# A change to a kernel

A Trainium2 kernel in Tile. Each change is traced through the code before it is run; then its result is given, and at the end why.

## The inputs

From the reference program:

~~~python
D_MODEL = 2048
BATCH = 1
SEQ = 512
DEPTH = 1
ATTN_WIDTH = D_MODEL // 2
ATTN_HEAD_DIM = 128
ATTN_HEADS = ATTN_WIDTH // ATTN_HEAD_DIM
DILATED_BRANCHES = ((128, 1), (512, 4), (2048, 16))
ROPE_THETA = 500000.0
ROPE_DIM = ATTN_HEAD_DIM // 4
HG_WIDTH = D_MODEL - ATTN_WIDTH
HG_EXPAND = 128
HG_HEADS = HG_WIDTH // HG_EXPAND
HG_CHUNK = 64
MIX_WIDTH = ATTN_WIDTH + HG_WIDTH
IN_COLS = 3 * ATTN_WIDTH + 4 * HG_WIDTH
D_FF = 4 * D_MODEL
N_MOD = 6
EPS = 1e-6
kernel_name = 'hybrid_dilated_attn_hgrn2_block'
_drawn_inputs = setup_inputs
def setup_inputs(seed: int = 0) -> dict:
    key = jax.random.key(seed)
    ks = jax.random.split(key, 20)
    f32 = jnp.float32
    nrm = lambda k, shape, scale: jax.random.normal(k, shape, f32) * scale
    gain = lambda k, shape: 1.0 + 0.05 * jax.random.normal(k, shape, f32)
    x = jax.random.normal(ks[0], (BATCH, SEQ, D_MODEL), f32)
    c = jax.random.normal(ks[1], (BATCH, D_MODEL), f32)
    positions = (jnp.arange(SEQ, dtype=jnp.int32)[None, :]
                 + jax.random.randint(ks[2], (BATCH, 1), 0, 4096, dtype=jnp.int32))
    return {
        'x': x,
        'c': c,
        'positions': positions,
        'norm1_w': gain(ks[3], (DEPTH, D_MODEL)),
        'w_ada': nrm(ks[4], (DEPTH, D_MODEL, N_MOD * D_MODEL), 0.5 * D_MODEL ** -0.5),
        'b_ada': nrm(ks[5], (DEPTH, N_MOD * D_MODEL), 0.02),
        'w_in': nrm(ks[6], (DEPTH, D_MODEL, IN_COLS), D_MODEL ** -0.5),
        'q_norm_w': gain(ks[7], (DEPTH, ATTN_HEAD_DIM)),
        'k_norm_w': gain(ks[8], (DEPTH, ATTN_HEAD_DIM)),
        'attn_out_norm_w': gain(ks[9], (DEPTH, ATTN_WIDTH)),
        'hg_lb_logits': nrm(ks[10], (DEPTH + 1, HG_WIDTH), 0.5),
        'hg_norm_w': gain(ks[11], (DEPTH, HG_EXPAND)),
        'w_out': nrm(ks[12], (DEPTH, MIX_WIDTH, D_MODEL), MIX_WIDTH ** -0.5),
        'norm2_w': gain(ks[13], (DEPTH, D_MODEL)),
        'w_ff1': nrm(ks[14], (DEPTH, D_MODEL, D_FF), D_MODEL ** -0.5),
        'w_ff2': nrm(ks[15], (DEPTH, D_FF, D_MODEL), D_FF ** -0.5),
    }
def setup_inputs(seed=0):
    import zlib
    import numpy as np
    out = dict(_drawn_inputs(seed))
    spreads = {}
    factors = {'norm1_w': 4.863,
     'q_norm_w': 8.0,
     'k_norm_w': 8.0,
     'attn_out_norm_w': 31.162,
     'hg_lb_logits': 7.483,
     'hg_norm_w': 7.366,
     'norm2_w': 8.0}
    for name, (base, spread) in spreads.items():
        noise = np.random.default_rng([zlib.crc32(name.encode()), seed]).standard_normal(out[name].shape)
        drawn = base * np.exp(spread * noise) if base else spread * noise
        out[name] = __import__('jax').numpy.asarray(drawn.astype(out[name].dtype))
    for name, factor in factors.items():
        out[name] = (out[name] * factor).astype(out[name].dtype)
    return out
~~~

## The kernel

This version passes the check below. Parts that the changes do not touch are left out, as marked.

~~~python
from contextlib import ExitStack
import concourse.bass as bass
import concourse.tile as tile
from concourse import mybir
from concourse._compat import with_exitstack
from concourse.masks import make_identity
F32 = mybir.dt.float32
F32R = mybir.dt.float32r
I32 = mybir.dt.int32
AF = mybir.ActivationFunctionType
ALU = mybir.AluOpType
AX = mybir.AxisListType
P = 128
D = 2048
S = 512
NK = D // P
NT = S // P
AH = 8
HH = 8
DH = 128
FF = 4 * D
EPS = 1e-6
MAGIC = 12582912.0
# ... lines 24 to 27 left out
NLEV = 6
QS = float(DH) ** -0.5
def _split(nc, pool, src, n=512, eng=None):
    hi = pool.tile([P, 512], F32R, name="whi", tag="whi")[:, 0:n]
    lo = pool.tile([P, 512], F32R, name="wlo", tag="wlo")[:, 0:n]
    nc.scalar.copy(hi, src)
    (eng or nc.vector).tensor_tensor(lo, src, hi.bitcast(F32), op=ALU.subtract)
    return hi, lo
@with_exitstack
def hybrid_block(ctx, tc, x, c, positions, norm1_w, w_ada, b_ada, w_in, q_norm_w, k_norm_w,
# ... lines 38 to 48 left out
    const = ctx.enter_context(tc.tile_pool(name="const", bufs=1))
    pw = ctx.enter_context(ExitStack())
    wr = pw.enter_context(tc.tile_pool(name="wr", bufs=4))
    pa = ctx.enter_context(ExitStack())
    ca = pa.enter_context(tc.tile_pool(name="ca", bufs=1))
    dr = ctx.enter_context(tc.tile_pool(name="dr", bufs=1, space=bass.MemoryType.DRAM))
    ps = ctx.enter_context(tc.tile_pool(name="ps", bufs=4, space=bass.MemoryType.PSUM))
    def bank(name, tag="bg"):
        return ps.tile([P, 512], F32, name=name, tag=tag)
    ident = const.tile([P, P], F32, name="ident")
    make_identity(nc, ident)
    mhalf = const.tile([P, 32], F32, name="mhalf")
    pool.memset(mhalf, -0.5)
    crow = ca.tile([P, P], F32, name="crow", tag="rows")
# ... lines 63 to 67 left out
    n1c = const.tile([P, NK], F32, name="n1c")
    dve.tensor_copy(n1c, ps_c[:, NK:2 * NK])
    bcol = const.tile([P, 96], F32, name="bcol")
    dve.tensor_copy(bcol, ps_c[:, 2 * NK:P])
    sc = const.tile([P, NK], F32, name="sc")
    sig_ready = act.activation(sc, ps_c[:, 0:NK], AF.Sigmoid)
    sc_ready = dve.tensor_tensor(sc, ps_c[:, 0:NK], sc, op=ALU.mult)
    rows = ca.tile([P, P], F32, name="rows", tag="rows")
    pool.memset(rows, 0.0)
    posi = ca.tile([NT, P], I32, name="posi")
# ... lines 78 to 82 left out
    cols = const.tile([P, 48], F32, name="cols")
    n2c, aoc, hgc, posc = cols[:, 0:16], cols[:, 16:24], cols[:, 40:41], cols[:, 44:48]
    rw = ca.tile([P, 2, 32], F32, name="rw")
    wcol = ca.tile([P, 2], F32, name="wcol")
# ... lines 87 to 90 left out
    lnc_sb = ca.tile([P, 512], F32, name="lnc_sb")
    pool.dma_start(lnc_sb, lnc)
    hgm = ca.tile([P, NLEV, 32], F32, name="hgm")
    pool.dma_start(hgm, hgmask.rearrange("p (l t) -> p l t", t=32))
    ifq = ca.tile([P, 16], F32, name="ifq")
    pool.dma_start(ifq, inv_freq.broadcast_to([P, 16]))
    def gemv(view, vec, col0, n=512, early=False):
        accs = [(work("acc") if early else gv.tile([P, 512], F32, name="acc"))[:, 0:n] for _ in range(2)]
        nk = 512 // n
        for k0 in range(0, NK, nk):
            raw = spare.pop(0) if early and spare else slot("araw") if early else gv.tile([P, 512], F32, name="araw", bufs=4)
# ... lines 102 to 111 left out
    def run_all(g):
        for _ in g:
            pass
        return gemv.acc
    def to_cols(accs, dst):
        nb = accs[0].shape[1] // P
        parts = 1 if nb == 4 else 2
# ... lines 119 to 129 left out
    g1c = const.tile([P, NK], F32, name="g1c")
    s1c = const.tile([P, NK], F32, name="s1c")
    g2c = const.tile([P, NK], F32, name="g2c")
    s2c = const.tile([P, NK], F32, name="s2c")
    gcol = const.tile([P, NK], F32, name="gcol")
    def mod_cols(kind, b, dst, nw, n=512, early=False):
        for _ in gemv(ada_v, sc, kind * D + b * n, n, early):
            yield
        nb = n // P
        d = dst[:, b * nb:(b + 1) * nb]
        yield from to_cols(gemv.acc, d)
        dve.tensor_tensor(d, d, bcol[:, kind * NK + b * nb:kind * NK + (b + 1) * nb], op=ALU.add)
        if nw is not None:
            mod_cols.last = dve.scalar_tensor_tensor(d, d, 1.0, nw[:, b * nb:(b + 1) * nb], op0=ALU.add, op1=ALU.mult)
        yield
    def mod_rows(kind, dst):
        col = gcol
        for b in range(4):
            yield from mod_cols(kind, b, col, None)
        yield
        pr = bank("pr")
        pe.transpose(pr[0:NK, 0:P], col, ident)
        row = work("row")
        act.copy(row[0:NK, 0:P], pr[0:NK, 0:P])
        nc.sync.dma_start(dst.rearrange("o (r p) -> (o r) p", p=P), row[0:NK, 0:P])
        yield
    def load_w(view, k0, c0, n=512, eng=None, ahead=True, raws=None):
        with tc.high_priority() if ahead else ExitStack():
            raw = wr.tile([P, 2, n], F32, name="wraw", tag="raw", bufs=4)
            nc.sync.dma_start(raw, view[:, k0:k0 + 2, c0:c0 + n])
            if raws is not None:
                raws[:] = [raw[:, 0], raw[:, 1]]
            return [_split(nc, wr, raw[:, j], n, eng if j else None) for j in range(2)]
    def tok_mm(banks, hi, lo, whi, wlo, first, last):
        for ti in range(NT):
            ts = slice(ti * P, (ti + 1) * P)
            pe.matmul(banks[ti], lhsT=hi[:, ts], rhs=whi, start=first, stop=False)
            pe.matmul(banks[ti], lhsT=hi[:, ts], rhs=wlo, start=False, stop=False)
            pe.matmul(banks[ti], lhsT=lo[:, ts], rhs=whi, start=False, stop=last)
    def ch_mm(banks, hi, lo, whi, wlo, first, last):
        for j in range(len(banks)):
            js = slice(j * P, (j + 1) * P)
            pe.matmul(banks[j], lhsT=whi[:, js], rhs=hi, start=first, stop=False)
            pe.matmul(banks[j], lhsT=whi[:, js], rhs=lo, start=False, stop=False)
            pe.matmul(banks[j], lhsT=wlo[:, js], rhs=hi, start=False, stop=last)
    def rstd_of(dst, ss, n, inv_n):
        dve.tensor_scalar(dst, ss, inv_n, EPS, op0=ALU.mult, op1=ALU.add)
        pool.tensor_tensor(dst, dst, mhalf[:, 0:n], op=ALU.pow)
    io = pa.enter_context(tc.tile_pool(name="io", bufs=30))
    pk = ctx.enter_context(ExitStack())
    gv = pk.enter_context(tc.tile_pool(name="gv", bufs=2))
    wk = pk.enter_context(tc.tile_pool(name="wk", bufs=8))
    atp = pk.enter_context(tc.tile_pool(name="atp", bufs=1))
    sm = pk.enter_context(tc.tile_pool(name="sm", bufs=4))
    edge = ctx.enter_context(tc.tile_pool(name="edge", bufs=1, side="right"))
    edge.tile([P, 24], F32, name="edge_pad")
    ph = ctx.enter_context(ExitStack())
    hp = ph.enter_context(tc.tile_pool(name="hp", bufs=1, side="right"))
    def slot(name, dt=F32):
        return io.tile([P, 512], dt, name=name, tag="io")
    def work(name, dt=F32):
        return wk.tile([P, 512], dt, name=name, tag="wk")
    def pair(i):
        return [hp.tile([P, S], F32R, name=f"{c}{i}", tag=f"{c}{i}") for c in ("hi", "lo")]
    def split_to(hl, src):
        act.copy(hl[0], src)
        dve.tensor_tensor(hl[1], src, hl[0].bitcast(F32), op=ALU.subtract)
# ... lines 197 to 200 left out
    for _ in range(8):
        next(first_scale)
    xs = [[slot("xs") for _ in range(4)] for _ in range(NT)]
    ssx = sm.tile([P, NT, 4], F32, name="ssx", bufs=1)
    rx = sm.tile([P, NT], F32, name="rx", bufs=1)
    for q in range(4):
        for ti in range(NT):
            nc.sync.dma_start(xs[ti][q], x_t[:, ti, q * 512:(q + 1) * 512])
    for q in range(4):
        for ti in range(NT):
# ... lines 211 to 221 left out
    spare.extend(hp.tile([P, 512], F32, name="araw", tag=f"{c}{k}") for k in range(8, NK) for c in ("hi", "lo"))
    for _ in range(8):
        next(second_scale)
    xnT = []
    for q in range(4):
        for ti in range(NT):
# ... lines 228 to 231 left out
        for j in range(4):
# ... lines 233 to 237 left out
            xnT.append(t)
    def first_groups(c_f, c_q, before, after):
        bt = [bank("prj", tag="mm") for _ in range(4)]
        bc = [bank("prc") for _ in range(2)]
# ... lines 242 to 251 left out
    def scale_block(k0):
        if k0 == 0:
            run_all(second_scale)
        elif k0 < 14:
            run_all(mod_cols(1, k0 // 2 + 1, g1c, n1c, 256, True))
        for k in (k0, k0 + 1):
            scaled(k)
    def shift_start(k0):
        if k0 == 14:
            for _ in range(12):
                bg_step()
    shift_done, behind = set(), []
    def shift_gen(b):
        yield from mod_cols(0, b, s1c, None, 512, True)
        shift_done.add(b)
    def shift_block(k0):
        behind.extend((k0, k0 + 1))
        for _ in range(8):
            bg_step()
        while k0 == NK - 2 and len(shift_done) < 4:
            bg_step()
        for k in [k for k in behind if k // 4 in shift_done]:
            shifted(k)
            behind.remove(k)
    def scaled(k):
        for l, t in zip((hhi, hlo), pair(k)):
            l.append(t)
        act.activation(xnT[k], xnT[k], AF.Copy, scale=g1c[:, k:k + 1])
        act.copy(hhi[k], xnT[k])
        dve.tensor_tensor(hlo[k], xnT[k], hhi[k].bitcast(F32), op=ALU.subtract)
    def shifted(k):
        act.activation(hhi[k], xnT[k], AF.Identity, bias=s1c[:, k:k + 1])
        act.activation(xnT[k], xnT[k], AF.Identity, bias=s1c[:, k:k + 1])
        dve.tensor_tensor(hlo[k], xnT[k], hhi[k].bitcast(F32), op=ALU.subtract)
    bgw = []
    def bg_step():
        while bgw:
            try:
                return next(bgw[0])
            except StopIteration:
                bgw.pop(0)
    tasks = []
    def tick(n=1):
        for _ in range(n):
            while tasks:
                try:
                    next(tasks[0])
                    break
                except StopIteration:
                    tasks.pop(0)
    owed = [0.0]
    def project(c0, mm, rate=1.85, after=None):
        banks = [bank("prj", tag="mm") for _ in range(4)]
        for k0 in range(0, NK, 2):
# ... lines 306 to 319 left out
    def split_mix():
        if len(mixp) == NK or mix[korder[len(mixp)]] is None:
            return False
        mixp.append(pair(len(mixp)))
        split_to(mixp[-1], mix[korder[len(mixp) - 1]])
        return True
    def split_early(k):
        if k >= 8 and len(mixp) < k - 1:
            split_mix()
    def evac(banks, name):
        ts = []
        for ti in range(NT):
            t = slot(name)
            with tc.high_priority():
                act.copy(t, banks[ti])
            ts.append(t)
        return ts
    def qk_norm(ts, i, rs):
        for ti in range(NT):
            jk = wk.tile([P, 512], F32, name="jk", tag="ev", bufs=2)
# ... lines 340 to 344 left out
            r = sm.tile([P, 4, 4, 16], F32, name="rot", bufs=2)
# ... lines 346 to 355 left out
        if i == 1:
            for ti in range(NT):
                for h in range(4):
                    hs = slice(h * DH, (h + 1) * DH)
                    act.activation(ts[ti][:, hs], ts[ti][:, hs], AF.Copy, scale=rs[:, ti, h:h + 1])
                yield
    def qk(c0, name, i):
        ts = evac(project(c0, tok_mm), name)
        rs = sm.tile([P, NT, 4], F32, name=f"rs{i}", bufs=2)
        bgw.insert(0, qk_norm(ts, i, rs))
        return ts if i else (ts, rs)
    def attention(qr, ks, vs):
        qs, rsq = qr
        place = {3: (0, 0), 2: (1, 0), 0: (1, 384), 1: (2, 0)}
        def heads_t(h):
            tT = []
            for i, src in enumerate((qs, ks)):
                pt = bank("ptq")
                for ti in range(NT):
                    pe.transpose(pt[:, ti * P:(ti + 1) * P], src[ti][:, h * DH:(h + 1) * DH], ident)
                t = work("qT")
                act.activation(t, pt, AF.Copy, scale=wcol[:, i:i + 1])
                tT.append(t)
            return tT
        def scores(h, qT, kT):
            lsum = sm.tile([P, NT], F32, name="lsum")
            m = sm.tile([P, NT], F32, name="m")
            ps_s = [bank("pscore") for _ in range(3)]
            s_sb = [work("s_sb") for _ in range(3)]
            for ti in (3, 2, 0, 1):
                n = (ti + 1) * P
                b, o = place[ti]
                pe.matmul(ps_s[b][:, o:o + n], lhsT=qT[:, ti * P:(ti + 1) * P], rhs=kT[:, 0:n], start=True, stop=True)
            for ti in (3, 2, 0, 1):
                n = (ti + 1) * P
# ... lines 391 to 399 left out
        def weights_t(s_sb):
            p_sb = []
            for b, tis in enumerate(((3,), (2, 0), (1,))):
                pT = bank("pT")
                p_sb.append(work("p_sb"))
                for ti in tis:
                    o = place[ti][1]
                    for sj in range(ti + 1):
                        c = slice(o + sj * P, o + (sj + 1) * P)
                        pe.transpose(pT[:, c], s_sb[b][:, c], ident)
                n = 256 if b == 2 else 512
                act.copy(p_sb[b][:, 0:n], pT[:, 0:n])
            return p_sb
        def values(h, p_sb, lsum):
            hs = slice(h * DH, (h + 1) * DH)
            po = bank("po")
            for ti in range(NT):
                b, o = place[ti]
                for sj in range(ti + 1):
                    pe.matmul(po[:, ti * P:(ti + 1) * P], lhsT=p_sb[b][:, o + sj * P:o + (sj + 1) * P],
                              rhs=vs[sj][:, hs], start=sj == 0, stop=sj == ti)
            dve.reciprocal(lsum, lsum)
            for ti in range(NT):
                dve.tensor_scalar(qs[ti][:, hs], po[:, ti * P:(ti + 1) * P], lsum[:, ti:ti + 1], None, op0=ALU.mult)
# ... lines 424 to 438 left out
    def attention_out(aos):
        ssa = sm.tile([P, NT, 2], F32, name="ssa", bufs=1)
        ra = sm.tile([P, NT], F32, name="ra", bufs=1)
        for ti in range(NT):
            for u in range(2):
                jk = wk.tile([P, 512], F32, name="jk", tag="ev", bufs=2)
# ... lines 445 to 455 left out
    def to_mix(k, src, hs, wcol):
        pt = bank("ptm")
        for ti in range(NT):
            pe.transpose(pt[:, ti * P:(ti + 1) * P], src[ti][:, hs], ident)
        mix[k] = slot("mix")
        act.activation(mix[k], pt, AF.Identity, scale=wcol)
    at_bufs = []
    def forget(hd, src, f, bias=0.0):
        act.activation(f, src, AF.Sigmoid, bias=bias)
        dve.tensor_scalar(f, f, omlb[:, hd:hd + 1], lb[:, hd:hd + 1], op0=ALU.mult, op1=ALU.add)
    def hgrn_q(ht):
        qb = project(3072 + ht * 512, ch_mm)
        qs = []
        for h in range(4):
            q = slot("gq")
            with tc.high_priority():
                act.copy(q, qb[h])
            qs.append(q)
        for q in qs:
            sg = wk.tile([P, 512], F32, name="sg", tag="ev", bufs=2)
# ... lines 476 to 478 left out
        return qs
    def blocks32(dst, lhs, rhs):
        for b in range(16):
            r0 = (b % 4) * 32
            bs = slice(b * 32, b * 32 + 32)
            pe.matmul(dst[r0:r0 + 32, (b // 4) * 32:(b // 4) * 32 + 32], lhsT=lhs[:, bs], rhs=rhs[:, bs],
                      start=True, stop=True)
    def hgrn_head(h, f, q, vs, ss):
        hs = slice(h * DH, (h + 1) * DH)
        AT = at_bufs[h % 2]
        far_sb = atp.tile([P, 6, P], F32, name="far_sb")
# ... lines 490 to 492 left out
        near = sm.tile([P, 4, 32], F32, name="near", bufs=2)
        def level(L):
            with tc.high_priority(offset=400):
                return level_ops(L)
        def level_ops(L):
# ... lines 498 to 500 left out
            if L == 1:
                dve.tensor_copy(zv[:, :, 0], kv[:, :, 0])
            else:
                dve.tensor_tensor(zv[:, :, 0], kv[:, :, 0], sv[:, :, 0], op=ALU.mult)
            dve.tensor_tensor(zv[:, :, 1], qv[:, :, 1], pv[:, :, 1], op=ALU.mult)
            if L < 256:
                if L == 1:
                    pool.memset(Sx, 1.0)
                    dve.tensor_copy(sv[:, :, 0], pv[:, :, 1])
                else:
                    dve.tensor_tensor(sv[:, :, 0], sv[:, :, 0], pv[:, :, 1, L - 1:L].broadcast_to([P, n, L]), op=ALU.mult)
                dve.tensor_tensor(pv[:, :, 1], pv[:, :, 1], pv[:, :, 0, L - 1:L].broadcast_to([P, n, L]), op=ALU.mult)
            return z
        def masked(src, l0, nl):
            mt = work("mt")[:, 0:nl * P].rearrange("p (l b t) -> p l b t", l=nl, t=32)
            for l in range(nl):
                dve.tensor_tensor(mt[:, l], src[:, l], hgm[:, l0 + l:l0 + l + 1].broadcast_to([P, 4, 32]), op=ALU.mult)
            if nl == 4:
                dve.tensor_tensor(mt[:, 0:2], mt[:, 0:2], mt[:, 2:4], op=ALU.add)
            return mt
# ... lines 521 to 545 left out
        for b in range(8):
            r0 = (b % 2) * 64
            c0 = (b // 2) * 32
            pe.matmul(pC[r0:r0 + 32, c0:c0 + 32], lhsT=z[:, b * 64:b * 64 + 32], rhs=z[:, b * 64 + 32:b * 64 + 64],
                      start=True, stop=True)
        z = zn
        yield
        zn = level(128)
        for b in range(4):
            pe.matmul(pC[0:64, P + b * 64:P + 64 + b * 64], lhsT=z[:, b * P:b * P + 64],
                      rhs=z[:, b * P + 64:b * P + P], start=True, stop=True)
        p32 = pC.rearrange("p (b t) -> p b t", t=32)
        act.copy(AT[0:32, :, 32:64], p32[0:32, 0:4])
        act.copy(AT[64:96, :, 96:128], p32[64:96, 0:4])
        act.copy(AT[0:64, :, 64:128], pC.rearrange("p (b t) -> p b t", t=64)[0:64, 2:6])
        z = zn
        yield
        zn = level(256)
        pD = bank("pD")
        for u in range(2):
            pe.matmul(pD[:, u * P:(u + 1) * P], lhsT=z[:, u * 256:u * 256 + P], rhs=z[:, u * 256 + P:u * 256 + 2 * P],
                      start=True, stop=True)
        act.copy(far_sb[:, 0:2].rearrange("p b t -> p (b t)"), pD[:, 0:256])
        z = zn
        yield
        pE = bank("pE")
        for u in range(2):
            pe.matmul(pE[:, u * 256:(u + 1) * 256], lhsT=z[:, u * P:(u + 1) * P], rhs=z[:, 256:512], start=True, stop=True)
        act.copy(far_sb[:, 2:6].rearrange("p b t -> p (b t)"), pE)
        yield
        tile_of = {(i, i): AT[:, i] for i in range(4)}
        for i, at in enumerate(((0, 1), (2, 3), (0, 2), (0, 3), (1, 2), (1, 3))):
            tile_of[at] = far_sb[:, i]
        po = bank("pho")
        for ti in range(NT):
            for sj in range(ti + 1):
                pe.matmul(po[:, ti * P:(ti + 1) * P], lhsT=tile_of[(sj, ti)], rhs=vs[sj][:, hs],
                          start=sj == 0, stop=sj == ti)
        act.copy(f, po)
        for ti in range(NT):
            t = slice(ti * P, (ti + 1) * P)
            act.activation(q[:, t], f[:, t], AF.Square, accum_out=ss[:, h, ti:ti + 1])
        yield
    def hgrn(fs, qs, vs, rs):
        ss = sm.tile([P, 4, NT], F32, name="hss", bufs=2)
        for h in range(4):
            yield from hgrn_head(h, fs[h], qs[h], vs, ss)
        rstd_of(rs.rearrange("p t h -> p (t h)"), ss.rearrange("p t h -> p (t h)"), 16, 1.0 / DH)
    def hg_gate(ht):
        gb = project(6144 + ht * 512, tok_mm, after=split_early if ht else None)
        gs = []
        for ti in range(NT):
            g = slot("gg")
            with tc.high_priority():
                act.copy(g, gb[ti])
            gs.append(g)
        for g in gs:
            sg = wk.tile([P, 512], F32, name="sg", tag="ev", bufs=2)
# ... lines 604 to 607 left out
    def hg_out(ht, gs, os_, rs):
        for _ in range(3):
            yield
        for h in range(4):
            hs = slice(h * DH, (h + 1) * DH)
            for ti in range(NT):
                dve.scalar_tensor_tensor(gs[ti][:, hs], os_[h][:, ti * P:(ti + 1) * P], rs[:, h, ti:ti + 1],
                                         gs[ti][:, hs], op0=ALU.mult, op1=ALU.mult)
            yield
            to_mix(8 + ht * 4 + h, gs, hs, hgc)
    for b in range(4):
        bgw.append(shift_gen(b))
    later = []
    gate1 = dr.tile([1, D], F32, name="gate1")
    gate2 = dr.tile([1, D], F32, name="gate2")
    later.append(mod_rows(2, gate1))
    for b in range(4):
        later.append(mod_cols(4, b, g2c, n2c))
        later.append(mod_cols(3, b, s2c, None))
    for i in range(2):
        at = ca.tile([P, 4, P], F32, name=f"AT{i}")
        pool.memset(at, 0.0)
        at_bufs.append(at)
    def keep(banks, name, scale=1.0):
        ts = []
        for b in banks:
            t = slot(name)
            act.activation(t, b, AF.Copy, scale=scale)
            ts.append(t)
        return ts
    def shift_through(col0):
        yield from gemv(win_v, s1c, col0, early=col0 < 4096 + 512)
        col = sm.tile([P, 8], F32, name="scol", bufs=2)
        yield from to_cols(gemv.acc, col[:, 0:4])
        for h in range(4):
            if col0 == 3072:
                dve.tensor_scalar(col[:, 4 + h:5 + h], col[:, h:h + 1], QS, None, op0=ALU.mult)
                sg = wk.tile([P, 512], F32, name="sg", tag="ev", bufs=2)
                act.activation(sg, hq0[h], AF.Sigmoid, scale=1.0 / QS, bias=col[:, h:h + 1])
                dve.scalar_tensor_tensor(hq0[h], hq0[h], col[:, 4 + h:5 + h], sg, op0=ALU.add, op1=ALU.mult)
            else:
                f, hd = ((f0, h), (f1, 4 + h))[(col0 - 4096) // 512]
                forget(hd, f[h], f[h], col[:, h:h + 1])
# ... lines 651 to 655 left out
    with tc.issue_after(mod_cols.last.ins):
        posf = ca.tile([NT, P], F32, name="posf")
        dve.tensor_copy(posf, posi)
        ps_v = bank("ps_v")
        pe.transpose(ps_v[:, 0:P], rows, ident)
        pe.transpose(ps_v[:, P:P + NT], posf, ident[0:NT, 0:NT])
        dve.tensor_copy(cols[:, 0:41], ps_v[:, 0:41])
        dve.tensor_copy(posc, ps_v[:, P:P + NT])
        lbm = ca.tile([P, 8], F32, name="lbm")
        lbe = ca.tile([P, 16], F32, name="lbe")
        lb = ca.tile([P, 8], F32, name="lb")
        omlb = ca.tile([P, 8], F32, name="omlb")
# ... lines 668 to 676 left out
        rot_w = ca.tile([P, 2, 4, NT, 16], F32, name="rot_w")
# ... lines 678 to 680 left out
        for ti in range(NT):
# ... lines 682 to 684 left out
        for e in (20, 10, 0):
# ... lines 686 to 689 left out
            if e:
                dve.scalar_tensor_tensor(rem, k, -PI2 * u, rem, op0=ALU.mult, op1=ALU.add)
            turns.append((k, u))
        for part in (PI2_1, PI2_2, PI2_3):
            for k, u in turns:
# ... lines 695 to 715 left out
    hrs = [sm.tile([P, 4, NT], F32, name=f"hrs{i}", bufs=1) for i in range(2)]
# ... lines 717 to 719 left out
    bgw[:] = later
    tasks.append(hgrn(f0, hq0, hv0, hrs[0]))
    q0 = qk(0, "aq", 0)
    k0_ = qk(1024, "ak", 1)
    v0 = evac(project(2048, tok_mm), "av")
    tasks.append(attention(q0, k0_, v0))
    hq1 = hgrn_q(1)
    hv1 = evac(project(5120 + 512, tok_mm), "gi")
    tasks.append(hgrn(f1, hq1, hv1, hrs[1]))
    q1 = qk(512, "aq", 0)
    k1 = qk(1024 + 512, "ak", 1)
    v1 = evac(project(2048 + 512, tok_mm), "av")
    tasks.append(attention(q1, k1, v1))
    gs = hg_gate(0)
    tasks.append(hg_out(0, gs, f0, hrs[0]))
    tasks.append(attention_out((q0[0], q1[0])))
    gs = hg_gate(1)
    tasks.append(hg_out(1, gs, f1, hrs[1]))
    while bgw:
        bg_step()
    def project_out(q, rate, after):
        banks = [bank("prj", tag="bg" if q % 2 and i < 2 else "mm") for i in range(4)]
        for i0 in range(0, NK, 2):
            for j, (whi, wlo) in enumerate(load_w(wout_v, korder[i0], q * 512)):
                i = i0 + j
                while q == 0 and len(mixp) <= i:
                    if not split_mix():
                        tick()
                while q == 0 and split_mix():
                    pass
                tok_mm(banks, *mixp[i], whi, wlo, i == 0, i == NK - 1)
                tick()
                owed[0] += rate
                while owed[0] >= 1.0:
                    bg_step()
                    owed[0] -= 1.0
                after(i)
        return banks
    def nothing(i):
        pass
    banks = project_out(0, 0, nothing)
    while tasks:
        tick()
    pk.close()
    pa.close()
    up = pw.enter_context(tc.tile_pool(name="up", bufs=1))
    xr = pw.enter_context(tc.tile_pool(name="xr", bufs=4))
    up_ = ctx.enter_context(ExitStack())
    gp = up_.enter_context(tc.tile_pool(name="gp", bufs=1))
    x1p = up_.enter_context(tc.tile_pool(name="x1p", bufs=1))
    gv = up_.enter_context(tc.tile_pool(name="gv2", bufs=2))
    wk = gv
    gate1_bc = gp.tile([P, D], F32, name="gate1_bc", tag="gate")
    for q in range(4):
        qs_ = slice(q * 512, (q + 1) * 512)
        nc.sync.dma_start(gate1_bc[:, qs_], gate1[:, qs_].broadcast_to([P, 512]))
    bgw.append(mod_rows(5, gate2))
    x1 = [[x1p.tile([P, 512], F32, name=f"x1_{ti}_{q}") for q in range(4)] for ti in range(NT)]
    x1d = dr.tile([S, D], F32, name="x1d").rearrange("(t p) d -> p t d", p=P)
    ss2 = const.tile([P, NT, 4], F32, name="ss2")
    r2 = const.tile([P, NT], F32, name="r2")
    uT = [up.tile([P, S], F32, name=f"u{k}") for k in range(NK)]
    h2 = [None] * NK
    def x1_transposed(q, tag):
        yield
        yield
        for j in range(4):
            k = q * 4 + j
            pt = bank("pt2", tag=tag)
            for ti in range(NT):
                pe.transpose(pt[:, ti * P:(ti + 1) * P], x1[ti][q][:, j * P:(j + 1) * P], ident)
            act.activation(uT[k], pt, AF.Copy, scale=g2c[:, k:k + 1])
            yield
    def u_split(k):
        if k < 12:
            h2[k] = pair(k)
            split_to(h2[k], uT[k])
    def residual(q, banks):
        qs_ = slice(q * 512, (q + 1) * 512)
        with tc.high_priority():
            for ti in range(NT):
                dve.tensor_tensor(x1[ti][q], banks[ti], gate1_bc[:, qs_], op=ALU.mult)
        for ti in range(NT):
            t = x1[ti][q]
            dve.tensor_tensor(t, t, xin[ti], op=ALU.add)
            act.activation(xin[ti], t, AF.Square, accum_out=ss2[:, ti, q:q + 1])
            pool.dma_start(x1d[:, ti, qs_], t)
    for q in range(4):
        xin = []
        for ti in range(NT):
            t = xr.tile([P, 512], F32, name="xin", tag="x")
            act.dma_start(t, x_t[:, ti, q * 512:(q + 1) * 512])
            xin.append(t)
        if q:
            banks = project_out(q, 1.7, u_split if q == 3 else nothing)
        residual(q, banks)
        tasks.append(x1_transposed(q, "bg" if q < 3 else "mm"))
    while bgw:
        bg_step()
    dve.tensor_reduce(r2, ss2, axis=AX.X, op=ALU.add)
    rstd_of(r2, r2, NT, 1.0 / D)
    def first_hidden():
        banks = [bank("f1") for _ in range(4)]
        accs = [gv.tile([P, 512], F32, name="acc") for _ in range(2)]
        rbc = gv.tile([P, 512], F32, name="rbc", bufs=1)
        raws = []
        for k0 in range(0, NK, 2):
            for j, (whi, wlo) in enumerate(load_w(ff1_v, k0, 0, 512, None, raws=raws)):
# ... lines 828 to 832 left out
                if k < 2:
                    dve.tensor_scalar(accs[k], raws[j], s2c[:, k:k + 1], None, op0=ALU.mult)
                else:
                    dve.scalar_tensor_tensor(accs[k % 2], raws[j], s2c[:, k:k + 1], accs[k % 2], op0=ALU.mult, op1=ALU.add)
                if 2 <= k < 8:
                    tick()
                if k == 8:
                    pr = bank("prow", tag="mm")
                    for ti in range(NT):
                        pe.transpose(pr[:, ti * P:(ti + 1) * P], r2[:, ti:ti + 1].broadcast_to([P, P]), ident)
                    act.copy(rbc, pr)
                if k >= 8:
                    for i in range((k - 8) * 2, (k - 8) * 2 + 2):
                        if i <= k:
                            h2_finish(i, rbc)
        bias = sm2
        run_all(to_cols(accs, bias))
        for j in range(4):
            r = xr.tile([P, 512], F32, name="relu", tag="x")
            dve.tensor_tensor(r, banks[j], rbc, op=ALU.mult)
            act.activation(r, r, AF.Relu, bias=bias[:, j:j + 1])
            yield r
    def h2_finish(k, rbc):
        dve.tensor_tensor(uT[k], uT[k], rbc, op=ALU.mult)
        act.activation(h2[k][0], uT[k], AF.Identity, bias=s2c[:, k:k + 1])
        act.activation(uT[k], uT[k], AF.Identity, bias=s2c[:, k:k + 1])
        dve.tensor_tensor(h2[k][1], uT[k], h2[k][0].bitcast(F32), op=ALU.subtract)
    def hidden(g):
        banks = [bank("f1", tag="mm" if g % 2 else "bg") for _ in range(4)]
        for k0 in range(0, NK, 2):
            for j, (whi, wlo) in enumerate(load_w(ff1_v, k0, g * 512)):
                k = k0 + j
                ch_mm(banks, *h2[k], whi, wlo, k == 0, k == NK - 1)
                if k >= 4:
                    tick()
        for j in range(4):
            r = xr.tile([P, 512], F32, name="relu", tag="x")
            act.activation(r, banks[j], AF.Relu)
            yield r
    NG = FF // 512
    FORMS = 7
    PLAIN = 4
    KG = 4
    def forms_in_dram(name, n):
        return [dr.tile([n * FORMS * P, 512], F32, name=f"{name}_{c}d").rearrange("(g i p) n -> g i p n", i=FORMS, p=P)
                for c in ("hi", "lo")]
    fparts, hparts = forms_in_dram("f", NG), forms_in_dram("h", KG)
    def make_forms(fs, dst, g, stage):
        a21, a11, a22, a12, s1, s2, s4 = (fs[:, i] for i in range(FORMS))
        dve.tensor_tensor(s1, a21, a22, op=ALU.add)
        dve.tensor_tensor(a21, a11, a21, op=ALU.subtract)
        dve.tensor_tensor(s2, s1, a11, op=ALU.subtract)
        dve.tensor_tensor(s4, a12, s2, op=ALU.subtract)
        yield
        for a, b in ((0, 2), (2, 4), (4, 6), (6, 7)):
            hi, lo = (stage()[:, 0:b - a] for _ in range(2))
            act.copy(hi, fs[:, a:b])
            dve.tensor_tensor(lo, fs[:, a:b], hi.bitcast(F32), op=ALU.subtract)
            for d, t in zip(dst, (hi, lo)):
                pool.dma_start(d[g, a:b].rearrange("i p n -> p i n"), t.rearrange("p i a t -> p i (a t)").bitcast(F32))
            yield
    def block(fs, j):
        return fs[:, j % 2 * 2:j % 2 * 2 + 2, j // 2]
    def halves(t):
        return t.rearrange("p (s t) -> p s t", t=256)
    def plain_forms():
        return stg.tile([P, FORMS, 2, 256], F32, name="fs", bufs=1)
    def plain_stage():
        return stg.tile([P, 2, 2, 256], F32R, name="part", bufs=7)
    def input_forms(u):
        fs = plain_forms()
        for j in range(4):
            act.copy(block(fs, j), halves(uT[4 * u + j]))
        yield
        yield from make_forms(fs, hparts, u, plain_stage)
    sm2 = const.tile([P, 4], F32, name="f1bias")
    st_ = ctx.enter_context(ExitStack())
    for g in range(PLAIN):
        rs = list(hidden(g) if g else first_hidden())
        if g == 0:
            up_.close()
            stg = st_.enter_context(tc.tile_pool(name="stg", bufs=1, reuse_waits="tile"))
        fs = plain_forms()
        for j, r in enumerate(rs):
            dve.tensor_tensor(block(fs, j), halves(r), halves(r), op=ALU.mult)
        for _ in make_forms(fs, fparts, g, plain_stage):
            pass
        if g == 0:
            tasks.extend(input_forms(u) for u in range(KG))
    while tasks:
        tick()
    st_.close()
    pw.close()
    ph.close()
    s_ = {}
    pools = {}
    for n, b in (("raw12", 4), ("spl3", 1), ("s15", 1), ("raw22", 4), ("spl1", 1), ("spl2", 1), ("s67", 1), ("raw21", 4),
                 ("fs2", 1), ("stA", 3), ("raw11", 4), ("spl0", 1), ("stB", 1), ("fp", 4)):
        pools[n] = ctx.enter_context(tc.tile_pool(name=n, bufs=b, reuse_waits="tile"))
        if n[0:2] in ("s1", "s6"):
            for i in n[1:3]:
                for t in range(2):
                    s_[int(i), t] = pools[n].tile([P, 512], F32, name=f"s{i}{t}")
    res_ = ctx.enter_context(ExitStack())
    res = res_.enter_context(tc.tile_pool(name="res", bufs=1, side="right", reuse_waits="tile"))
# ... lines 938 to 940 left out
    NC = NG // KG
    kept = {}
    def operand(src, c, i):
        def load(t, d, g):
            n = t.shape[1]
            pool.dma_start(t.rearrange("p g a t -> p g (a t)").bitcast(F32),
                           d[g:g + n, slot_of[i]].rearrange("g p n -> p g n"))
            return t
        if src is hparts and i in (4, 2):
            if i not in kept:
                kept[i] = [load(res.tile([P, KG, 2, 256], F32R, name=f"R{n}{i}"), d, 0) for d, n in zip(src, "hl")]
            return [[t[:, u] for u in range(KG)] for t in kept[i]]
        out_ = [[], []]
        for h in range(0, KG, 2):
            for o, d, n in zip(out_, src, "hl"):
                t = load(pools["fp"].tile([P, 2, 2, 256], F32R, name=f"F{n}"), d, KG * c + h)
                o.extend(t[:, u] for u in range(2))
        return out_
    def weights(view, g0, c0, order):
        w = {}
        second = ((1, 1), (0, 1)) if order[1] == 3 else ((0, 1), (1, 1))
        with tc.high_priority():
            for e, n in ((0, 0), *second, (1, 0)):
                for u in range(KG):
                    w[u, e, n] = raw = pools[f"raw{e + 1}{n + 1}"].tile([P, 2, 512], F32, name="raw2")
                    nc.sync.dma_start(raw, view[:, g0 + u, e, :, c0 + n * 512:c0 + (n + 1) * 512])
        return w
    split_done = []
    def sum_of(dst, a, b, first):
        with tc.issue_after(split_done[7].ins) if first else ExitStack():
            dve.tensor_tensor(dst, a, b, op=ALU.subtract)
    def part(i, u, w, first):
        b11, b12, b21, b22 = (w[u, e, n] for e in range(2) for n in range(2))
        if i == 5:
            sum_of(b11, b12, b11, first)
        if i == 6:
            sum_of(b11, b22, b11, first)
        if i == 7:
            sum_of(b12, b22, b12, first)
        if i == 4:
            sum_of(b11, b11, b21, first)
        src = {1: b11, 5: b11, 6: b11, 4: b11, 7: b12, 2: b21, 3: b22}[i]
        hi = pools[f"spl{u}"].tile([P, 2, 512], F32R, name="vhi")
        lo = pools[f"spl{u}"].tile([P, 2, 512], F32R, name="vlo")
        act.copy(hi, src)
        split_done.append(dve.tensor_tensor(lo, src, hi.bitcast(F32), op=ALU.subtract))
        return hi, lo
    def product(i, src, c, w, tag, by_tile, first, early):
        banks = [bank("f2", tag=tag) for _ in range(2)]
        fh, fl = operand(src, c, i)
        def mm(u, whi, wlo, ts_):
            for a in range(2):
                for t in ts_:
                    ts = slice(t * P, (t + 1) * P)
                    first, end = u + a == 0, u + a == KG
                    pe.matmul(banks[t], lhsT=fh[u][:, a, ts], rhs=whi[:, a], start=first, stop=False)
                    pe.matmul(banks[t], lhsT=fh[u][:, a, ts], rhs=wlo[:, a], start=False, stop=False)
                    pe.matmul(banks[t], lhsT=fl[u][:, a, ts], rhs=whi[:, a], start=False, stop=end)
        if by_tile:
            ws = [part(i, u, w, first) for u in range(KG)]
            for t in range(2):
                for u in range(KG):
                    mm(u, *ws[u], (t,))
        else:
            for u in range(KG):
                with tc.high_priority() if early else ExitStack():
                    ws = part(i, u, w, first)
                mm(u, *ws, range(2))
                tick()
        return banks
    staged = [0]
    def stage():
        staged[0] += 1
        return pools["stB" if staged[0] % 4 == 0 else "stA"].tile([P, 2, 2, 256], F32R, name="part2")
    def turn(b, n):
        fs = pools["fs2"].tile([P, FORMS, 2, 256], F32, name="fs2")
        for j in (0, 2, 1, 3):
            pt = bank("pt3")
            for ti in range(NT):
                pe.transpose(pt[:, ti * P:(ti + 1) * P], s_[((5, 7), (6, 1))[ti // 2][1 - n], ti % 2][:, j * P:(j + 1) * P],
                             ident)
            act.activation(block(fs, j), halves(pt), AF.Relu)
            if j >= 2:
                v = fs[:, (j - 2) * 2:(j - 2) * 2 + 2]
                act.activation(v, v, AF.Square)
        yield
        yield from make_forms(fs, fparts, 2 * b + n, stage)
    def combine(i, t, b, third):
        s1, s5, s6, s7 = (s_[j, t] for j in (1, 5, 6, 7))
        if i in (1, 5):
            act.copy(s_[i, t], b)
        if i == 6:
            dve.tensor_tensor(s6, s1, b, op=ALU.add)
        if i == 7:
            dve.tensor_tensor(s7, s6, b, op=ALU.add)
            dve.tensor_tensor(s6, s6, s5, op=ALU.add)
            dve.tensor_tensor(s5, s5, s7, op=ALU.add)
            if third:
                dve.tensor_tensor(s6, s6, third[t], op=ALU.add)
        if i == 3 and not third:
            dve.tensor_tensor(s6, s6, b, op=ALU.add)
        if i == 4:
            dve.tensor_tensor(s7, s7, b, op=ALU.subtract)
        if i == 2:
            dve.tensor_tensor(s1, s1, b, op=ALU.add)
    def turned(b, n):
        tasks.append(turn(b, n))
        while len(tasks) > 1:
            tick()
        tick()
    for b in range(PLAIN // 2, NG // 2):
        first = b == PLAIN // 2
        w = weights(ff1_s, 0, b * 1024, first_order if first else order)
        third = None
        for j, i in enumerate(first_order if first else order):
            banks = product(i, hparts, 0, w, "bg" if first and j < 2 else "mm", False, first, first and j < 2)
            if first and i == 3:
                third = banks
                continue
            if i == 1 and not first:
                turned(b - 1, 0)
            for t in range(2):
                combine(i, t, banks[t], third)
            if i == 4:
                turned(b, 1)
    while len(tasks):
        tick()
    res_.close()
    late = ctx.enter_context(tc.tile_pool(name="late", bufs=1, side="right", reuse_waits="tile"))
    accs7 = {(i, t): late.tile([P, 512], F32, name=f"a{i}{t}") for i in (3, 4, 2) for t in range(2)}
    for i, o in ((1, 5), (5, 6), (6, 1), (7, 7)):
        for t in range(2):
            accs7[i, t] = s_[o, t]
    sums = {(r, n, t): late.tile([P, 512], F32, name=f"d{r}{n}{t}") for r in range(2) for n in range(2) for t in range(2)}
    gates = []
    def gated(y, q, r, n, t):
        d = sums[r, n, t]
        dve.tensor_tensor(y, y, gates[q][:, n], op=ALU.mult)
        dve.tensor_tensor(d, d, y, op=ALU.add)
    def place(q, r, n, t):
        return slice(2 - 2 * r + t, 3 - 2 * r + t), slice(q * 1024 + n * 512, q * 1024 + (n + 1) * 512)
    def residual_in(q):
        if not gates:
            t = pools["fs2"].tile([P, FORMS, 2, 256], F32, name="gate2", tag="fs2")
            gates.extend(t[:, 2 * i:2 * i + 2].rearrange("p i a t -> p i (a t)") for i in range(2))
        act.dma_start(gates[q], gate2[:, q * 1024:(q + 1) * 1024].rearrange("o (n c) -> o n c", n=2)
                      .broadcast_to([P, 2, 512]))
        for (r, n, t), d in sums.items():
            ti, cs = place(q, r, n, t)
            act.dma_start(d, x1d[:, ti, cs].rearrange("p o n -> p (o n)"))
    def store(q, r, n, t):
        ti, cs = place(q, r, n, t)
        nc.sync.dma_start(o_t[:, ti, cs].rearrange("p o n -> p (o n)"), sums[r, n, t])
    def finish(q, i, t, b):
        A = {j: accs7[j, t] for j in order}
# ... lines 1096 to 1104 left out
            dve.tensor_tensor(A[6], A[6], A[5], op=ALU.add)
            dve.tensor_tensor(A[5], A[5], A[7], op=ALU.add)
            gated(A[5], q, 1, 1, t)
            store(q, 1, 1, t)
        if i == 3:
            dve.tensor_tensor(A[3], A[3], A[6], op=ALU.add)
            gated(A[3], q, 0, 1, t)
            store(q, 0, 1, t)
        if i == 4:
            dve.tensor_tensor(A[4], A[7], A[4], op=ALU.subtract)
            gated(A[4], q, 1, 0, t)
            store(q, 1, 0, t)
        if i == 2:
            dve.tensor_tensor(A[1], b, gates[q][:, 0], op=ALU.mult)
            dve.tensor_tensor(sums[0, 0, t], sums[0, 0, t], A[1], op=ALU.add)
            store(q, 0, 0, t)
    for q in range(2):
        for c in range(NC):
            w = weights(ff2_s, c * KG, q * 1024, order)
            for j, i in enumerate(order):
                banks = product(i, fparts, c, w, "mm", i == 2 and c == NC - 1, False, False)
                if q + c + j == 0:
                    turned(NG // 2 - 1, 0)
                for t in range(2):
                    if c == 0:
                        done = act.copy(accs7[i, t], banks[t])
                    elif c < NC - 1:
                        dve.tensor_tensor(accs7[i, t], accs7[i, t], banks[t], op=ALU.add)
                    else:
                        finish(q, i, t, banks[t])
            if c == 0:
                with tc.issue_after(done.ins):
                    residual_in(q)
    ordered.close()
_INS = ['x', 'c', 'positions', 'norm1_w', 'w_ada', 'b_ada', 'w_in', 'q_norm_w', 'k_norm_w', 'attn_out_norm_w',
        'hg_lb_logits', 'hg_norm_w', 'w_out', 'norm2_w', 'w_ff1', 'w_ff2']
_OUTS = [((1, S, D), 'float32')]
def _constants():
    import numpy as np
    t = np.arange(P)[:, None]
    s = np.arange(P)[None, :]
    blocks = []
    for d in (3, 2, 1, 0):
        dist = d * P + t - s
        cnt = ((dist >= 0) & (dist <= 128)).astype(np.float64)
        cnt += (dist >= 0) & (dist % 4 == 0)
        cnt += (dist >= 0) & (dist % 16 == 0)
        blocks.append(np.where(cnt > 0, np.log(np.maximum(cnt, 1.0)), -1e30))
    lnc = np.concatenate(blocks, axis=1).astype(np.float32)
    s = np.arange(32)[:, None]
    t = np.arange(32)[None, :]
    lev = [s == t]
    for L in (1, 2, 4, 8, 16):
        lev.append((s // (2 * L) == t // (2 * L)) & (s % (2 * L) < L) & (t % (2 * L) >= L))
    m = np.stack(lev, axis=1).astype(np.float32).reshape(32, NLEV * 32)
    inv = (500000.0 ** (-np.arange(16, dtype=np.float64) * 2.0 / 32)).astype(np.float32)[None]
    return {"lnc": lnc, "hgmask": np.tile(m, (4, 1)), "inv_freq": inv}
def _program(arrays):
    import concourse.bacc as bacc
    nc = bacc.Bacc("TRN2", target_bir_lowering=False, num_devices=1)
    args = [nc.dram_tensor(n, a.shape, mybir.dt.from_np(a.dtype), kind="ExternalInput").ap()
            for n, a in arrays.items()]
    args.append(nc.dram_tensor("out_0_dram", _OUTS[0][0], F32, kind="ExternalOutput").ap())
    with tile.TileContext(nc, schedule_with_timeline_sim=True) as tc:
        hybrid_block(tc, *args)
    return nc
def kernel(**inputs):
    import numpy as np
    from concourse.bass_utils import run_bass_kernel_spmd
    arrays = {f"in_{n}_dram": np.ascontiguousarray(inputs[n]) for n in _INS}
    arrays.update({f"in_{n}_dram": np.ascontiguousarray(a) for n, a in _constants().items()})
    nc = _program(arrays)
    r = run_bass_kernel_spmd(nc, [arrays], core_ids=[0])
    return r.results[0]["out_0_dram"]
~~~

## The check

Each version is built for the chip and then run in the instruction-level simulator with its race detector on. The run must end, and the outputs must be finite and agree with the reference within bounds. A version can fail by a data race, a semaphore race, a deadlock, NaN or inf, wrong values, a read of memory that it has not written, or a refusal by the build. The simulator fills memory that was never written with NaN and refuses most reads of bytes that still belong to an earlier tile. Tile gives a tile its slot at its first write; tiles of one tag take their slots in the order in which the code first writes them, while other ready work may be reordered; a deadlock over slots is found when the kernel is built.

## Change 1, to the kernel above

~~~diff
--- before.py
+++ after.py
@@ -863,7 +863,7 @@
             for j, (whi, wlo) in enumerate(load_w(ff1_v, k0, g * 512)):
                 k = k0 + j
                 ch_mm(banks, *h2[k], whi, wlo, k == 0, k == NK - 1)
-                if k >= 4:
+                if k >= 2:
                     tick()
         for j in range(4):
             r = xr.tile([P, 512], F32, name="relu", tag="x")
@@ -877,7 +877,7 @@
         return [dr.tile([n * FORMS * P, 512], F32, name=f"{name}_{c}d").rearrange("(g i p) n -> g i p n", i=FORMS, p=P)
                 for c in ("hi", "lo")]
     fparts, hparts = forms_in_dram("f", NG), forms_in_dram("h", KG)
-    def make_forms(fs, dst, g, stage):
+    def make_forms(fs, dst, g, stage, in_place=False):
         a21, a11, a22, a12, s1, s2, s4 = (fs[:, i] for i in range(FORMS))
         dve.tensor_tensor(s1, a21, a22, op=ALU.add)
         dve.tensor_tensor(a21, a11, a21, op=ALU.subtract)
@@ -885,7 +885,8 @@
         dve.tensor_tensor(s4, a12, s2, op=ALU.subtract)
         yield
         for a, b in ((0, 2), (2, 4), (4, 6), (6, 7)):
-            hi, lo = (stage()[:, 0:b - a] for _ in range(2))
+            hi = stage()[:, 0:b - a]
+            lo = fs[:, a:b].bitcast(F32R) if in_place else stage()[:, 0:b - a]
             act.copy(hi, fs[:, a:b])
             dve.tensor_tensor(lo, fs[:, a:b], hi.bitcast(F32), op=ALU.subtract)
             for d, t in zip(dst, (hi, lo)):
@@ -1012,23 +1013,23 @@
     def stage():
         staged[0] += 1
         return pools["stB" if staged[0] % 4 == 0 else "stA"].tile([P, 2, 2, 256], F32R, name="part2")
-    def turn(b, n):
+    def turn(b, n, cs):
         fs = pools["fs2"].tile([P, FORMS, 2, 256], F32, name="fs2")
         for j in (0, 2, 1, 3):
             pt = bank("pt3")
             for ti in range(NT):
-                pe.transpose(pt[:, ti * P:(ti + 1) * P], s_[((5, 7), (6, 1))[ti // 2][1 - n], ti % 2][:, j * P:(j + 1) * P],
+                pe.transpose(pt[:, ti * P:(ti + 1) * P], cs[((5, 7), (6, 1))[ti // 2][1 - n]][ti % 2][:, j * P:(j + 1) * P],
                              ident)
             act.activation(block(fs, j), halves(pt), AF.Relu)
             if j >= 2:
                 v = fs[:, (j - 2) * 2:(j - 2) * 2 + 2]
                 act.activation(v, v, AF.Square)
         yield
-        yield from make_forms(fs, fparts, 2 * b + n, stage)
-    def combine(i, t, b, third):
-        s1, s5, s6, s7 = (s_[j, t] for j in (1, 5, 6, 7))
+        yield from make_forms(fs, fparts, 2 * b + n, stage, True)
+    def combine(i, t, b, cs, third):
+        s1, s5, s6, s7 = (cs[j][t] for j in (1, 5, 6, 7))
         if i in (1, 5):
-            act.copy(s_[i, t], b)
+            act.copy(cs[i][t], b)
         if i == 6:
             dve.tensor_tensor(s6, s1, b, op=ALU.add)
         if i == 7:
@@ -1043,34 +1044,39 @@
             dve.tensor_tensor(s7, s7, b, op=ALU.subtract)
         if i == 2:
             dve.tensor_tensor(s1, s1, b, op=ALU.add)
-    def turned(b, n):
-        tasks.append(turn(b, n))
+    def turned(*a):
+        tasks.append(turn(*a))
         while len(tasks) > 1:
             tick()
         tick()
+    def after(cs):
+        return {1: cs[5], 5: cs[6], 6: cs[1], 7: cs[7]}
+    cs = {i: [s_[i, t] for t in range(2)] for i in (1, 5, 6, 7)}
     for b in range(PLAIN // 2, NG // 2):
         first = b == PLAIN // 2
         w = weights(ff1_s, 0, b * 1024, first_order if first else order)
         third = None
+        if not first:
+            before, cs = cs, after(cs)
         for j, i in enumerate(first_order if first else order):
             banks = product(i, hparts, 0, w, "bg" if first and j < 2 else "mm", False, first, first and j < 2)
             if first and i == 3:
                 third = banks
                 continue
-            if i == 1 and not first:
-                turned(b - 1, 0)
+            if i == 5 and not first:
+                turned(b - 1, 0, before)
             for t in range(2):
-                combine(i, t, banks[t], third)
+                combine(i, t, banks[t], cs, third)
             if i == 4:
-                turned(b, 1)
+                turned(b, 1, cs)
     while len(tasks):
         tick()
     res_.close()
     late = ctx.enter_context(tc.tile_pool(name="late", bufs=1, side="right", reuse_waits="tile"))
     accs7 = {(i, t): late.tile([P, 512], F32, name=f"a{i}{t}") for i in (3, 4, 2) for t in range(2)}
-    for i, o in ((1, 5), (5, 6), (6, 1), (7, 7)):
+    for i, ts in after(cs).items():
         for t in range(2):
-            accs7[i, t] = s_[o, t]
+            accs7[i, t] = ts[t]
     sums = {(r, n, t): late.tile([P, 512], F32, name=f"d{r}{n}{t}") for r in range(2) for n in range(2) for t in range(2)}
     gates = []
     def gated(y, q, r, n, t):
@@ -1123,8 +1129,8 @@
             w = weights(ff2_s, c * KG, q * 1024, order)
             for j, i in enumerate(order):
                 banks = product(i, fparts, c, w, "mm", i == 2 and c == NC - 1, False, False)
-                if q + c + j == 0:
-                    turned(NG // 2 - 1, 0)
+                if q + c == 0 and i == 5:
+                    turned(NG // 2 - 1, 0, cs)
                 for t in range(2):
                     if c == 0:
                         done = act.copy(accs7[i, t], banks[t])
~~~

### Trace

1. The hunks in order.
   - `hidden`: `if k >= 4: tick()` becomes `if k >= 2`. It sets how many steps of `tasks` are coded inside each `hidden(g)`. Those tasks use pool `stg`: tag `fs` (`bufs=1`) and `part` (`bufs=7`).
   - `make_forms`: new flag `in_place`. With it, `lo` is `fs[:, a:b].bitcast(F32R)` instead of a stage tile.
   - `turn`: takes `cs`, reads `cs[..][ti % 2]` in place of `s_[.., ti % 2]`, and passes `in_place=True`. It uses `fs2` (1 slot), `stA` (3), `stB` (1) and the bg banks.
   - `combine`: takes `cs`.
   - `turned(*a)`, `after(cs)` and the FF1 loop: names rotate per block, and `turned(b - 1, 0, before)` moves from product 1 to product 5.
   - `accs7`: filled from `after(cs)`. In the FF2 loop the last `turned` also moves to product 5.

2. Tick counts in `hidden`. The loop has k = 0..15. The old condition gives k = 4..15, which is 12 ticks. The new one gives k = 2..15, which is 14 ticks.

   The queue it feeds is `tasks.extend(input_forms(u) for u in range(KG))`, four generators, added after group 0. Each one yields once after the four `act.copy(block(fs, j), ...)`, once after the four sums in `make_forms`, and once for each of four groups. That is 6 yields. A tick that meets StopIteration pops the task and goes on to the next in the same tick.

3. What is already in `tasks` when the four are added? `while tasks: tick()` empties the list before `project_out(1..3)`. Each of those calls gives 16 ticks against the 6 yields of one `x1_transposed`, so only the task for q = 3 is left at the end. `first_hidden` gives it 6 ticks (`2 <= k < 8`), which reach its sixth and last yield. Its lines are partly left out, but any extra tick there could only exhaust the same task. Either way `hidden(1)` begins with no real step owed, and the first tick pops any spent generator without cost.

4. `hidden(1)` by hand with the old count of 12. Ticks 1 to 6 take `input_forms(0)` to its last yield and ticks 7 to 12 take `input_forms(1)` to its last. Every instruction of both is coded before `fs = plain_forms()` of group 1. The old number therefore sits on a task boundary: 12 = 2 × 6.

5. The same with 14. Ticks 1 to 12 go as before. Tick 13 starts `input_forms(2)`: it takes a tile of tag `fs` (call it F2) and codes the four ACT copies into it. Tick 14 codes the four sums into F2. There `hidden(1)` stops ticking.

   F2 still has readers that are not coded yet: for each group, `act.copy(hi, fs[:, a:b])` and `dve.tensor_tensor(lo, fs[:, a:b], ...)`.

6. The code after `list(hidden(1))`. `fs = plain_forms()` asks for another tile of `stg.tile([P, FORMS, 2, 256], F32, name="fs", bufs=1)`, call it G1. It is first written by `dve.tensor_tensor(block(fs, j), halves(r), halves(r), op=ALU.mult)`. Then `for _ in make_forms(fs, fparts, g, plain_stage): pass` codes all of group 1's stage tiles, eight of tag `part`. The remaining steps of `input_forms(2)` are coded only in `hidden(2)`, from its first tick on.

7. Can G1 get a slot? Tag `fs` has one slot and F2 holds it until all its accessors are done. Among those are the group copies coded in `hidden(2)`. So G1's first write waits for instructions that come later in the code. That alone need not be fatal, since other ready work may be reordered ahead. Are F2's group copies free to run ahead?

8. They are not. Each writes a tile from `plain_stage()`, tag `part`, and tiles of one tag are first written in code order. Group 1's eight `part` tiles come before F2's in the code. Group 1's first is written by `act.copy(hi, fs[:, a:b])`, which reads G1. The circle is:
   - G1's first write waits for F2's release;
   - F2's release waits for `act.copy` into F2's `part` tiles;
   - those first writes wait for the first writes of group 1's `part` tiles;
   - those read G1.

   The seven slots of `part` do not open the circle, because the order within the tag blocks it, not the number of slots. Reordering among engines cannot help, since no member is ready. The build's slot search stops here, before anything is simulated.

9. The in-place split. For group (0, 2), `act.copy(hi, fs[:, 0:2])` reads, then DVE writes `fs[:, 0:2]` from the same addresses minus `hi`. Does a later line need the old forms? All four sums are coded before the first yield, and each group names its own range, so no. Both dtypes have 4 bytes, and the output lies exactly on its input. The Trainium skill's page on VectorE performance modes warns of partial overlap for single-source operations in a 2-port mode; this is a two-input `tensor_tensor` with exact overlap. The copy's read and the subtract's write share a tile, so they are ordered. The DMA of `lo` becomes an accessor of `fs`, which delays its release but loses nothing.

10. Staging in `turn`. There are now four `stage()` calls per turn instead of eight. Calls 1 to 3 go to `stA` (3 slots) and call 4 to `stB` (`staged[0] % 4 == 0`). `turned` drains older tasks before it starts another, so two `fs2` tiles are never mixed as the two `fs` tiles are. That place is sound.

11. Rotation of names. `after` gives new 1 = old 5, new 5 = old 6, new 6 = old 1, new 7 = old 7. `turn(b-1, 1)` reads old 5 and old 6, and its transposes are coded inside `turned(b, 1, cs)` at product 4 of the earlier block. So new 1 may overwrite old 5 at product 1.

    `turn(b-1, 0)` reads old 7 and old 1, and is coded after product 5 but before `combine(5)`. New 6 and new 7 are written later, since 6 reads sum 1 and 7 reads sums 5 and 6. `before` is first bound at b = 3, where it is first used.

12. FF2. `accs7[1]` is `cs[5]`, whose reader is drained by `while len(tasks)`. `turned(NG // 2 - 1, 0, cs)` reads `cs[7]` and `cs[1]` before `accs7[6]` and `accs7[7]` are written. The exact `order` is in left-out lines, but 5 must precede 6 and 7 in the passing sums. No fault is found here.

13. Weighing. The rotation and the in-place split hold. The tick change leaves `input_forms(2)` half coded across group 1's use of a one-slot tag, and steps 7 and 8 close a circle through `fs` and `part` that depends on no timing. The forecast is a deadlock over slots, reported when the kernel is built.

Verdict before the run: it deadlocks (chance of passing: 4 in 100).

### Result

The version deadlocked.

~~~text
DeadlockException: Deadlock detected!
Tile raw2_12794 (needed by I-12795, InstDMACopy from kernel.py::967) is waiting for a slot of tag 'raw2' (without tag= or offset=, a tile's tag is its name) of pool 'raw11' (bufs=4); all of that tag's slots are held by raw2_12172, raw2_12174, raw2_12176, raw2_12178.
Tile fs_11390 (needed by I-11391, InstTensorTensor from kernel.py::918) is waiting for a slot of tag 'fs' (without tag= or offset=, a tile's tag is its name) of pool 'stg' (bufs=1); all of that tag's slots are held by fs_11361.
Tile relu_11756 (needed by I-11757, InstActivation from kernel.py::870) is waiting for a slot of tag 'x' of pool 'xr' (bufs=4); all of that tag's slots are held by relu_11382, relu_11384, relu_11386, relu_11388.
Tile raw2_12802 (needed by I-12803, InstDMACopy from kernel.py::967) is waiting for a slot of tag 'raw2' (without tag= or offset=, a tile's tag is its name) of pool 'raw12' (bufs=4); all of that tag's slots are held by raw2_12188, raw2_12190, raw2_12192, raw2_12194.
Tile f2_12204 (needed by I-12218, InstMatmult from kernel.py::997) is waiting for a slot of tag 'bg' of pool 'ps' (bufs=4); all of that tag's slots are held by f1_11423, f1_11424, f1_11425, f1_11426.
If the tiles on a line above must be live at the same time, raise bufs= for their tag or give some of them another tag.
  line 1182, in kernel: nc = _program(arrays)
  line 1174, in _program: with tile.TileContext(nc, schedule_with_timeline_sim=True) as tc:
~~~

## Trying a fix

Steps 5 to 8 found this: fs_11390 (kernel.py::918) is G1, fs_11361, the holder, is F2 in `stg` (bufs=1). `k >= 2` set it off. A repair must end `hidden(1)` between tasks; a seventh step in `input_forms` keeps all 14 ticks, 14 = 2 × 7.

~~~diff
--- before.py
+++ after.py
@@ -905,4 +905,6 @@
         for j in range(4):
             act.copy(block(fs, j), halves(uT[4 * u + j]))
+            if j == 1:
+                yield
         yield
         yield from make_forms(fs, hparts, u, plain_stage)
~~~

Each `input_forms` now yields seven times, so `hidden(1)` codes tasks 0 and 1 whole and `hidden(2)` tasks 2 and 3; no `fs` tile stays half coded across a group's own. No tile or byte is added. The risk is a left-out tick in `first_hidden`, which step 3 finds harmless, or a second fault in the later rotation or in-place split; both read sound. Chance of passing: 88 in 100.

The patched version passed the check.

The run confirms that seven steps per task remove the slot circle, and that the rest of the change passes with it; the patched version was not run on a chip. The patch cures the fault and gives up no part of the change. "A repair must end `hidden(1)` between tasks" is too strong: a second `fs` slot would also break the circle, if the space allows. The count 14 = 2 × 7 remains a hand-kept match.

## Why change 1 failed

The deciding rule is the check's own: tiles of one tag are first written in code order, so G1, which waits for the only `fs` slot, holds back its own `part` tiles and with them the `part` tiles of F2 that are coded after them. Before the change, each `hidden` that still had tasks ended on a task's last yield, so no `fs` tile was left with uncoded readers. That match of counts was the only protection.

On a chip. The build stops while the instructions are being ordered, so no program exists and nothing reaches a chip.

The trace in hindsight. The forecast was right, and by the real cause. Steps 5 to 8 decided it. The recount gives 14 ticks for k = 2..15, six yields per task and eight `part` tiles per `make_forms`, as stated. Step 3 touched left-out lines of `first_hidden` and step 12 left-out lines of `order`; the finding rests on neither. In step 11, that 6 reads sum 1 does not by itself put product 6 after product 5; the in-place sums in `part` do, since product 6 takes `b22` minus the `b11` that product 5 has already replaced by `b12 - b11`. The conclusion of that step stands. The patched version keeps the in-place split, the `stage()` count and the rotation of names, so its pass in the simulator supports what steps 9 to 12 found of them.

To carry over. When a change alters how many steps of a background generator are coded inside a loop, recount steps against the generator's yields: a task that stops while it holds the slot that the main code's next tile of that tag needs deadlocks if the steps that would release it first write tiles of another tag, coded after main-code tiles of that other tag whose writes depend on the waiting tile.
